# A change to a kernel

A Trainium2 kernel in raw Bass. Each change is traced through the code before it is run; then its result is given, and at the end why.

## The inputs

From the reference program:

~~~python
D_MODEL = 2048
BATCH = 1
SEQ = 256
DEPTH = 1
CHUNK = 64
Q_BLOCK = 128
MIX_WIDTH = D_MODEL
MLA_HEADS = 8
MLA_Q_RANK = 512
MLA_KV_RANK = 256
MLA_NOPE_DIM = 128
MLA_ROPE_DIM = 64
MLA_V_DIM = 128
FOX_HEADS = 8
FOX_HEAD_DIM = 128
D_FF = 5632
MACARON_WEIGHT = 0.5
ROPE_THETA = 10000.0
EPS = 1e-6
N_MOD = 9
FOX_WIDTH = FOX_HEADS * FOX_HEAD_DIM
IN_SIZES = (MLA_Q_RANK, MLA_KV_RANK, MLA_ROPE_DIM, FOX_WIDTH, FOX_WIDTH, FOX_WIDTH, FOX_HEADS)
IN_WIDTH = sum(IN_SIZES)
IN_OFFSETS = tuple(int(v) for v in np.cumsum(IN_SIZES)[:-1])
kernel_name = "hybrid_mla_fox_macaron_adaln_block"
_drawn_inputs = setup_inputs
def setup_inputs(seed: int = 0) -> dict:
    key = jax.random.key(seed)
    ks = jax.random.split(key, 32)
    f32 = jnp.float32
    L, D = DEPTH, D_MODEL
    def w(k, shape, fan_in, mult=1.0):
        return jax.random.normal(k, shape, f32) * (mult * fan_in ** -0.5)
    def gain(k, dim):
        return 1.0 + 0.05 * jax.random.normal(k, (L, dim), f32)
    return {
        "x": jax.random.normal(ks[0], (BATCH, SEQ, D), f32),
        "c": jax.random.normal(ks[1], (BATCH, D), f32),
        "w_ada": w(ks[2], (L, D, N_MOD * D), D, 0.5),
        "b_ada": 0.02 * jax.random.normal(ks[3], (L, N_MOD * D), f32),
        "g_ffn1_pre": gain(ks[4], D),
        "g_ffn1_post": gain(ks[5], D),
        "w1_gate": w(ks[6], (L, D, D_FF), D),
        "w1_up": w(ks[7], (L, D, D_FF), D),
        "w1_down": w(ks[8], (L, D_FF, D), D_FF),
        "g_mix_pre": gain(ks[9], D),
        "g_mix_post": gain(ks[10], D),
        "w_in": w(ks[11], (L, D, IN_WIDTH), D),
        "b_forget": jax.random.uniform(ks[12], (L, FOX_HEADS), f32, 1.0, 4.0),
        "g_q_a": gain(ks[13], MLA_Q_RANK),
        "w_uq": w(ks[14], (L, MLA_Q_RANK, MLA_HEADS * (MLA_NOPE_DIM + MLA_ROPE_DIM)), MLA_Q_RANK),
        "g_kv_a": gain(ks[15], MLA_KV_RANK),
        "w_ukv": w(ks[16], (L, MLA_KV_RANK, MLA_HEADS * (MLA_NOPE_DIM + MLA_V_DIM)), MLA_KV_RANK),
        "w_o": w(ks[17], (L, MIX_WIDTH, D), MIX_WIDTH),
        "g_ffn2_pre": gain(ks[18], D),
        "g_ffn2_post": gain(ks[19], D),
        "w2_gate": w(ks[20], (L, D, D_FF), D),
        "w2_up": w(ks[21], (L, D, D_FF), D),
        "w2_down": w(ks[22], (L, D_FF, D), D_FF),
    }
def setup_inputs(seed=0):
    import zlib
    import numpy as np
    out = dict(_drawn_inputs(seed))
    spreads = {}
    factors = {'g_ffn1_pre': 5.306,
     'g_ffn1_post': 6.992,
     'g_mix_pre': 3.447,
     'g_mix_post': 3.882,
     'g_q_a': 8.0,
     'g_kv_a': 6.447,
     'g_ffn2_pre': 5.647,
     'g_ffn2_post': 8.0}
    for name, (base, spread) in spreads.items():
        noise = np.random.default_rng([zlib.crc32(name.encode()), seed]).standard_normal(out[name].shape)
        drawn = base * np.exp(spread * noise) if base else spread * noise
        out[name] = __import__('jax').numpy.asarray(drawn.astype(out[name].dtype))
    for name, factor in factors.items():
        out[name] = (out[name] * factor).astype(out[name].dtype)
    return out
~~~

## The kernel

This version passes the check below. Parts that the changes do not touch are left out, as marked.

~~~python
from contextlib import ExitStack
import numpy as np
import concourse.bass as bass
from concourse import mybir
F32 = mybir.dt.float32
F32R = mybir.dt.float32r
BF16 = mybir.dt.bfloat16
ALU = mybir.AluOpType
ACT = mybir.ActivationFunctionType
AX_X = mybir.AxisListType.X
P = 128
SEQ = 256
TT = SEQ // P
D = 2048
KD = D // P
FF = 5632
Q_RANK, KV_RANK = 512, 256
NOPE, ROPE, DV = 128, 64, 128
# ... lines 19 to 21 left out
N_MOD = 9
IN_WIDTH = Q_RANK + KV_RANK + ROPE + 3 * HEADS * P + HEADS
NB = 512
# ... lines 25 to 42 left out
OPEN = 8
# ... lines 44 to 55 left out
class Block:
# ... lines 57 to 68 left out
    def half(self, u):
        return divmod(self.a + u, KD)
def make_plan():
# ... lines 72 to 93 left out
    tp, owner = {}, []
    def fills(name, n, by):
        tp[name] = len(owner)
        owner.extend((by * n)[:n])
    for f in ("1", "2"):
# ... lines 99 to 102 left out
        if f == "1":
            fills("modmix", 4, "va")
# ... lines 105 to 110 left out
    taken = [(o, owner[:n + 1].count(o)) for n, o in enumerate(owner)]
    return pl, tp, taken, order
def build(nc, A, const, out):
    pl, tp, taken, order = make_plan()
    ctx = ExitStack()
    with ctx:
        def sb(name, shape, dt=F32):
            return ctx.enter_context(nc.sbuf_tensor(name, shape, dt))
        def sem(name):
            return ctx.enter_context(nc.semaphore(name))
        mod = sb("mod", [P, N_MOD * KD])
        a_col = sb("a_col", [P, KD])
# ... lines 123 to 127 left out
        with nc.sbuf_tensor("raw", [P, RING, 2, NB], F32) as raw:
# ... lines 129 to 135 left out
        tmp = sb("tmp", [P, 2, NB])
        h_hi = sb("h_hi", [P, KD, SEQ], F32R)
        h_lo = sb("h_lo", [P, KD, SEQ], F32R)
        with ExitStack() as mix:
            def mx(name, shape, dt=F32):
                return mix.enter_context(nc.sbuf_tensor(name, shape, dt))
            qa_hi = mx("qa_hi", [P, Q_RANK // P, SEQ], F32R)
            qa_lo = mx("qa_lo", [P, Q_RANK // P, SEQ], F32R)
            ka_hi = mx("ka_hi", [P, KV_RANK // P, SEQ], F32R)
            ka_lo = mx("ka_lo", [P, KV_RANK // P, SEQ], F32R)
            fqk = mx("fqk", [P, 2 * HEADS, SEQ])
            fv = mx("fv", [P, TT, HEADS * P])
            v_mla = mx("v_mla", [P, TT, HEADS * DV])
            qnT = mx("qnT", [P, HEADS, SEQ])
            knT = mx("knT", [P, HEADS, SEQ])
            qrT = mx("qrT", [P, HEADS // 2, SEQ])
            krT = mx("krT", [P, 2, SEQ])
# ... lines 153 to 156 left out
            cumT = mx("cumT", [P, SEQ], BF16)
        chunk = SEQ
        with ExitStack() as start:
            start_acc = start.enter_context(nc.sbuf_tensor("start_acc", [P, 2, 2, NB], F32))
            start.enter_context(nc.sbuf_tensor("start_gap", [P, 8 * chunk], F32))
# ... lines 162 to 164 left out
        hid_hi = sb("hid_hi", [P, FF // P, SEQ], F32R)
        hid_lo = sb("hid_lo", [P, FF // P, SEQ], F32R)
# ... lines 167 to 192 left out
        tps = ctx.enter_context(nc.psum_tensor("tps", [P, 2, NB], F32))
# ... lines 194 to 205 left out
        t_full = sem("t_full")
        t_taken = {"v": sem("t_taken_v"), "a": sem("t_taken_a")}
        t_hi = sem("t_hi")
        h_ready = sem("h_ready")
# ... lines 210 to 224 left out
        chunk_scaled = sem("chunk_scaled")
        chunk_hi = sem("chunk_hi")
        chunk_lo = sem("chunk_lo")
        c_ready = sem("c_ready")
        gain_ready = sem("gain_ready")
# ... lines 230 to 260 left out
        XN = {"ffn1": 0, "mix": DB, "ffn2": 2 * DB}
        HR = {"ffn1": 0, "mix": 8, "qa": 16, "kv": 18, "ffn2": 19}
        TH = {}
        n_th = 0
        for k, n in (("mod1", 8), ("hid1", 2 * FB), ("modmix", 8), ("qa", 2), ("kv", 1), ("mod2", 8), ("hid2", 2 * FB)):
            TH[k] = n_th
            n_th += n
        XB = D // 2
        GATE = {"ffn1": 0, "mix": 1, "ffn2": 2}
        N_ATT = 2 * HEADS
        RUNS = {"gu1": [(b, 1) for b in range(OPEN_FF, FB)], "gu2": [(b, 1) for b in range(1, 5)] + [(5, FB - 5)]}
        def start_weight(w):
            for b in pl["pre"] + pl["gu1"]:
                if w < b.w_end:
# ... lines 275 to 281 stand in the diff
            if cp in (4, 5):
                return pair[(FIRST[name].g + 1) % 2][:, cp - 4, :]
            return tps[:, fill_of(name, cp) % 2, :]
        def fill_of(name, cp):
            return tp[name] + (cp if cp < 2 or name == "mod1" else cp - 4)
        def piece_full(name, cp):
            if 2 <= cp < 6:
                return turned, TURNED[name] + cp - 1
            return t_full, fill_of(name, cp) + 1
        def piece_scaled(name, cp):
            who = "va"[cp % 2]
            if 2 <= cp < 6:
                return scaled[who], TURNED[name] // 2 + cp // 2
            return t_taken[who], taken[fill_of(name, cp)][1]
# ... lines 296 to 301 left out
        def _(sp):
# ... lines 303 to 312 left out
            def stream(b, unit, i=0, per=0, per_w=0):
                for n, (kind, u) in enumerate(b.seq):
# ... lines 315 to 317 left out
                    else:
                        half, j = b.half(u)
                        load(b.r + n, ada[:, j, 2 * half:2 * half + 2, :])
# ... lines 321 to 327 left out
            def start_unit(w):
                turn, at, half = w // (2 * OPEN), w // 2 % OPEN, w % 2
                v = A["w1_up" if at % 2 else "w1_gate"].rearrange("(k p) n -> p k n", p=P)
                k, c0 = 4 * turn + 2 * half, at // 2 * NB
# ... lines 332 to 354 left out
            for f, gu, down in (("1", "gu1", "down1"), ("2", "gu2", "down2")):
# ... lines 356 to 360 left out
                for start, count in RUNS[gu]:
                    b = pl[gu][start]
                    if count == 1:
                        stream(b, gate_up(wg, wu, start))
                        continue
# ... lines 366 to 414 left out
        def _(act):
            def hi_unit(b, u, i=0, per=0, per_w=0, n=NB):
# ... lines 417 to 420 left out
                if b is pl["win"][1]:
                    act.wait_ge(forget_w_landed, 16)
                    nc.scalar.activation(w_hi[:, w % HI_RING, :, n:n + HEADS], forget[:, 2 * u:2 * u + 2, :], ACT.Copy)
                nc.scalar.activation(w_hi[:, w % HI_RING, :, 0:n], raw[:, r % RING, :, 0:n], ACT.Copy).then_inc(hi_ready, 1)
            def square_x(k, n):
# ... lines 426 to 431 left out
                nc.scalar.activation((tmp if n % 2 else s)[:, :, :].rearrange("p a b -> p (a b)"), x[:, t, c],
# ... lines 433 to 435 left out
            def normalise(k, tiles=(1,)):
                act.wait_ge(ref_ready, k + 1)
                for h in range(DB):
                    c = slice(h * NB, (h + 1) * NB)
                    for t in tiles:
                        nc.scalar.activation(y[:, t, c], x[:, t, c], ACT.Copy,
                                             scale=rstd[:, t:t + 1]).then_inc(xn_ready_a if t else xn_ready, 1)
            def root(k, width=D, t=slice(0, TT)):
                act.wait_ge(ms_ready, k + 1)
                nc.scalar.activation(rstd[:, t], total[:, t], ACT.Abs_reciprocal_sqrt, bias=eps[:],
                                     scale=1.0 / width).then_inc(rstd_ready, 1)
            def hi_piece(cp, dst):
                nc.scalar.activation(dst[:, 2 * cp:2 * cp + 2, :],
                                     tmp[:, cp % 2, :].rearrange("p (c t) -> p c t", c=2),
                                     ACT.Copy).then_inc(t_hi, 1)
            def hi_mod(name, cp, dst):
                act.wait_ge(t_taken["v"], taken[tp[name] + cp][1])
# ... lines 453 to 459 left out
            def act_piece(cp, name, h0, v):
                if cp % 2:
                    if cp > 1:
                        act.wait_ge(h_ready, h0 + cp - 1)
                    act.wait_ge(*piece_full(name, cp))
                    for c in range(2):
                        k, half = 2 * cp + c, slice(c * SEQ, (c + 1) * SEQ)
                        ins = nc.scalar.activation(tmp[:, cp % 2, half], piece_bank(name, cp)[:, half], ACT.Identity,
                                                   bias=mod[:, v * KD + k:v * KD + k + 1], scale=a_col[:, k:k + 1])
                    ins.then_inc(piece_scaled(name, cp)[0], 1)
                if cp == 0:
                    act.wait_ge(chunk_scaled, CHUNK0[name])
                    nc.scalar.activation(h_hi[:, 0, :], tmp[:, 0, 0:SEQ], ACT.Copy).then_inc(chunk_hi, 1)
                    act.wait_ge(*piece_scaled(name, cp))
                    nc.scalar.activation(h_hi[:, 1, :], tmp[:, 0, SEQ:], ACT.Copy).then_inc(t_hi, 1)
                    return
                act.wait_ge(*piece_scaled(name, cp))
                hi_piece(cp, h_hi)
            def modulate_piece(cp, h0, v):
                t0 = tp["mod1"]
                if cp > 1:
                    act.wait_ge(h_ready, h0 + cp - 1)
                act.wait_ge(t_full, t0 + cp + 1)
                act.wait_ge(gain_ready, cp // 2 + 1)
                for c in range(2):
                    k, half = 2 * cp + c, slice(c * SEQ, (c + 1) * SEQ)
                    ins = nc.scalar.activation(tmp[:, cp % 2, half], tps[:, (t0 + cp) % 2, half], ACT.Identity,
                                               bias=mod[:, v * KD + k:v * KD + k + 1], scale=a_col[:, k:k + 1])
                ins.then_inc(t_taken["a"], 1)
                act.wait_ge(t_taken["a"], taken[t0 + cp][1])
                hi_piece(cp, h_hi)
            def silu(b, i=0, per_w=0, per_g=0, t_prev=None, per_t=0, w=8):
                act.wait_ge(w_used, plus(b.w + w, i, per_w))
                if t_prev is not None:
                    act.wait_ge(t_full, plus(t_prev, i, per_t))
# ... lines 495 to 497 left out
            def hi_hid(t0, c0, i=0, per_t=0):
                for k in range(2):
                    act.wait_ge(t_full, plus(t0 + k + 1, i, per_t))
                    nc.scalar.activation(hid_hi[:, bass.ds(c0 + 2 * k, 2), :],
                                         tps[:, (t0 + k) % 2, :].rearrange("p (c t) -> p c t", c=2),
                                         ACT.Copy).then_inc(t_hi, 1)
            def gate_row(dst, t0, j0, n):
                for j in range(n):
                    act.wait_ge(t_full, t0 + j + 1)
                    nc.scalar.activation(dst[:, (j0 + j) * NB:(j0 + j + 1) * NB], tps[:, (t0 + j) % 2, :],
                                         ACT.Copy).then_inc(t_taken["a"], 1)
# ... lines 509 to 514 left out
            def branch_end(b, k_y, half, k_x=None, following=None):
                warm_root()
                for t in range(TT):
                    if t == 0:
                        act.wait_ge(half_used, half)
# ... lines 520 to 543 left out
            act.dma_start(fz[:, 0, 0, :], A["b_forget"].rearrange("(o h) -> o h", o=1).to_broadcast([P, HEADS])).then_inc(forget_landed, 16)
            act.wait_ge(c_landed, 16)
            nc.scalar.activation(c_col[:, 1, :], c_col[:, 0, :], ACT.Silu).then_inc(c_ready, 1)
            for n in range(4):
                square_x(N_X0, n)
            root(N_X0)
            act.wait_ge(cols_full, 1)
            normalise(N_X0, (0, 1))
            def start_hi(w):
                b, u = start_weight(w)
                hi_unit(b, u)
            def put_back(v):
                act.drain()
                for t in range(TT):
# ... lines 558 to 564 stand in the diff
            start_hi(3)
            for v in range(4 * OPEN):
                turn, at = v // OPEN, v % OPEN
                if v < 4 * OPEN - 2:
                    start_hi(2 * v + 4)
                    start_hi(2 * v + 5)
                if turn < 3:
                    act.wait_ge(w_used, 2 * v + 2)
                    for t in range(TT):
                        ins = nc.scalar.activation(partial(v)[:, t, :], pair[v % 2][:, t, :], ACT.Copy)
                    ins.then_inc(evac[v % 2], 1)
                elif at % 2 == 0:
                    t0 = tp["hid1"] + at
                    if at:
# ... lines 579 to 584 left out
                if turn < 3 and at == OPEN - 2:
                    for cp in (2 * turn + 2, 2 * turn + 3):
                        modulate_piece(cp, HR["ffn1"], 0)
            for f, gu, down in (("1", "gu1", "down1"), ("2", "gu2", "down2")):
                first = pl[gu][0]
                if f == "2":
                    normalise(N_XM)
                    modulate("mod2", HR["ffn2"], 6, first)
# ... lines 593 to 611 left out
                for n, b in enumerate(pl[down]):
                    for u in range(22):
                        if n == 0 and u < 2:
                            continue
# ... lines 616 to 624 left out
                modulate("modmix", HR["mix"], 3, win[0])
                def stage(b, dst, scale=1.0):
                    act.wait_ge(w_used, b.w_end)
                    for t in range(TT):
                        ins = nc.scalar.activation(dst(t), pair[b.g % 2][:, t, :], ACT.Copy, scale=scale)
# ... lines 630 to 638 left out
                for n in range(1, 8):
                    for u in range(8):
# ... lines 641 to 644 left out
                        if (n, u) == (4, 2):
                            act.wait_ge(fz_v, 1)
                            nc.scalar.activation(fz[:, 3], fz[:, 2], ACT.Exp, scale=-1.0).then_inc(fz_a, 1)
# ... lines 648 to 650 left out
                        if (n, u) == (6, 1):
                            act.wait_ge(sel_landed, 16 * 4)
                            nc.scalar.activation(sel_b[:], sel[:], ACT.Copy, scale=-FOX_SCALE).then_inc(sel_ready, 1)
# ... lines 654 to 684 left out
                for n in range(1, N_ATT + 6):
                    m = n - 6
                    if m >= 0:
                        act.wait_ge(o_full, m + 1)
                        nc.scalar.activation(h_hi[:, (m + HEADS) % N_ATT, :], mps[:, m % 2, 0:SEQ],
                                             ACT.Copy).then_inc(ohi_ready, 1)
                    m = n - 1
                    if m < N_ATT:
# ... lines 693 to 696 left out
                        if m >= 4:
                            act.wait_ge(t_full, tp["pt"] + m - 3)
                        for t in range(TT):
                            k0, k1 = (0, P) if t == 0 else (P, 3 * P)
                            ins = nc.scalar.activation(prob[:, m % 4, k0:k1], bank[:, k0:k1], ACT.Exp,
                                                       bias=nbias[:, m % 2, t:t + 1], scale=-1.0,
# ... lines 703 to 705 left out
                    if 0 <= m < N_ATT:
                        act.wait_ge(t_full, tp["pt"] + m + 1)
                        if m >= 2:
                            act.wait_ge(o_full, m - 1)
                        nc.scalar.activation(probT[:, m % 2, :], tps[:, (tp["pt"] + m) % 2, 0:3 * P],
                                             ACT.Copy).then_inc(t_taken["a"], 1)
# ... lines 712 to 715 left out
                for n, b in enumerate(wo):
                    for u in range(8):
                        if n == 0 and u < 5:
                            continue
# ... lines 720 to 724 left out
        def _(dve):
            def lo_unit(b, u, i=0, per=0, per_w=0, n=NB):
                r, w = b.r_of(u), b.w + u
                dve.wait_ge(hi_ready, plus(w + 1, i, per_w))
                if b is pl["win"][1]:
                    nc.vector.tensor_tensor(w_lo[:, r % RING, :, n:n + HEADS], forget[:, 2 * u:2 * u + 2, :],
                                            w_hi[:, w % HI_RING, :, n:n + HEADS], ALU.subtract)
                nc.vector.tensor_tensor(w_lo[:, r % RING, :, 0:n], raw[:, r % RING, :, 0:n],
                                        w_hi[:, w % HI_RING, :, 0:n], ALU.subtract).then_inc(raw_used, 1)
            def ada_unit(b, n, a):
                r, (half, j) = b.r + n, b.half(a)
                dve.wait_ge(raw_landed[r % RING], landed(r))
                into = acc[:, 0:2, :]
                if j == 0:
                    if not any(2 * half == first for first, _, _ in GROUPS):
# ... lines 740 to 750 left out
            def row_sums(q):
# ... lines 752 to 756 left out
                nc.vector.tensor_reduce(part_sum[:, at:at + 4 * DB], acc[:, 2, :].rearrange("p (b j) -> p b j", j=32),
                                        AX_X, ALU.add).then_inc(part_ready, 1)
# ... lines 759 to 781 left out
            def mod_columns(g):
# ... lines 783 to 785 left out
                nc.vector.tensor_tensor(mod[:, c], mps[:, 0, 0:DB * (end - first)], col[:, c], ALU.add).then_inc(mod_ready, 1)
            def power(k, width, columns, t=slice(0, TT)):
# ... lines 788 to 792 left out
                if columns > 1:
                    nc.vector.tensor_reduce(total[:, t], ssq[:, t, 0:columns], AX_X, ALU.add).then_inc(ms_ready, 1)
# ... lines 795 to 797 left out
                nc.vector.tensor_scalar(ms[:, t], total[:, t], 1.0 / width, EPS, ALU.mult, ALU.add)
                dve.drain()
            def refine(k, t=slice(0, TT)):
                dve.wait_ge(rstd_ready, k + 1)
                r, v, m = rstd[:, t], newton[:, t], ms[:, t]
                nc.vector.scalar_tensor_tensor(v, r, -0.5, r, ALU.mult, ALU.mult)
                dve.drain()
                nc.vector.tensor_tensor(v, v, m, ALU.mult)
                dve.drain()
                nc.vector.scalar_tensor_tensor(r, v, 1.5, r, ALU.add, ALU.mult).then_inc(ref_ready, 1)
                dve.drain()
            def normalise_tile0(h):
                c = slice(h * NB, (h + 1) * NB)
                nc.vector.tensor_scalar(y[:, 0, c], x[:, 0, c], rstd[:, 0:1], None, ALU.mult).then_inc(xn_ready, 1)
            def lo_piece(th, cp, dst_hi, dst_lo):
                dve.wait_ge(t_hi, TH[th] + cp + 1)
                nc.vector.tensor_tensor(dst_lo[:, 2 * cp:2 * cp + 2, :],
                                        tmp[:, cp % 2, :].rearrange("p (c t) -> p c t", c=2),
                                        dst_hi[:, 2 * cp:2 * cp + 2, :], ALU.subtract).then_inc(h_ready, 1)
            def scale_piece(t0, cp, gain, shift):
                dve.drain()
                dve.wait_ge(t_full, t0 + cp + 1)
                for c in range(2):
                    k, half = 2 * cp + c, slice(c * SEQ, (c + 1) * SEQ)
                    out, bank = tmp[:, cp % 2, half], tps[:, (t0 + cp) % 2, half]
                    if shift is None:
                        ins = nc.vector.tensor_scalar(out, bank, gain[:, k:k + 1], None, ALU.mult)
                    else:
                        ins = nc.vector.tensor_scalar(out, bank, gain[:, k:k + 1], shift[:, k:k + 1],
                                                      ALU.mult, ALU.add)
                ins.then_inc(t_taken["v"], 1)
            def modulate(name, shift, b):
                def scale(cp):
                    dve.drain()
                    dve.wait_ge(*piece_full(name, cp))
                    for c in range(2):
                        k, half = 2 * cp + c, slice(c * SEQ, (c + 1) * SEQ)
                        ins = nc.vector.tensor_scalar(tmp[:, cp % 2, half], piece_bank(name, cp)[:, half],
                                                      a_col[:, k:k + 1], shift[:, k:k + 1], ALU.mult, ALU.add)
                        if k == 0:
                            ins.then_inc(chunk_scaled, 1)
                    ins.then_inc(piece_scaled(name, cp)[0], 1)
                def lo(cp):
                    lo_piece(name, cp, h_hi, h_lo)
                def lo_first():
                    dve.wait_ge(chunk_hi, CHUNK0[name])
                    nc.vector.tensor_tensor(h_lo[:, 0, :], tmp[:, 0, 0:SEQ], h_hi[:, 0, :], ALU.subtract).then_inc(chunk_lo, 1)
                    dve.wait_ge(t_hi, TH[name] + 1)
                    nc.vector.tensor_tensor(h_lo[:, 1, :], tmp[:, 0, SEQ:], h_hi[:, 1, :], ALU.subtract).then_inc(h_ready, 1)
# ... lines 847 to 850 left out
                scale(0)
                lo_first()
                normalise_tile0(DB - 1)
                scale(2)
# ... lines 855 to 858 left out
                scale(4)
# ... lines 860 to 862 left out
                scale(6)
# ... lines 864 to 869 left out
            def gain_columns(v, pre):
                nc.vector.scalar_tensor_tensor(a_col[:], mod[:, (v + 1) * KD:(v + 2) * KD], 1.0,
                                               col[:, pre:pre + KD], ALU.add, ALU.mult)
                dve.drain()
                return mod[:, v * KD:(v + 1) * KD]
            def gate_columns(v, post, weight):
                nc.vector.scalar_tensor_tensor(g_col[:], mod[:, v * KD:(v + 1) * KD], weight,
                                               col[:, post:post + KD], ALU.mult, ALU.mult).then_inc(gate_ready, 1)
            def hidden(b, i=0, per_w=0, per_g=0):
# ... lines 879 to 881 left out
                for t in range(TT):
                    ins = nc.vector.tensor_tensor(s[:, t, :], s[:, t, :], pair[g % 2][:, t, :], ALU.mult)
                ins.then_inc(evac[g % 2], 1)
            def lo_hid(t0, th0, c0, i=0, per_t=0):
                for k in range(2):
                    dve.wait_ge(t_hi, plus(th0 + k + 1, i, per_t))
                    nc.vector.tensor_tensor(hid_lo[:, bass.ds(c0 + 2 * k, 2), :],
                                            tps[:, (t0 + k) % 2, :].rearrange("p (c t) -> p c t", c=2),
                                            hid_hi[:, bass.ds(c0 + 2 * k, 2), :],
                                            ALU.subtract).then_inc(t_taken["v"], 1)
            def evac_y(b, k, blk, gate, gate_fill, tiles=range(TT)):
                dve.wait_ge(t_taken["a"], taken[gate_fill][1])
                c = slice(blk * NB, (blk + 1) * NB)
                for t in tiles:
                    dve.wait_ge(sq_ready, SQ[k] + 2 * blk + t + 1)
                    ins = nc.vector.tensor_tensor(y[:, t, c], pair[b.g % 2][:, t, :], gate[:, c], ALU.mult)
                if t == TT - 1:
                    ins.then_inc(evac[b.g % 2], 1)
            def branch_end(b, k, gate, gate_fill, following=None):
                dve.wait_ge(t_taken["a"], taken[gate_fill][1])
                last = slice((DB - 1) * NB, DB * NB)
                for t in range(TT):
                    of_t = slice(t, t + 1)
                    power(k + t, D, DB, of_t)
                    ins = nc.vector.tensor_tensor(y[:, t, last], pair[b.g % 2][:, t, :], gate[:, last], ALU.mult)
# ... lines 907 to 910 left out
                    for h in range(D // width):
                        c = slice(h * width, (h + 1) * width)
                        nc.vector.scalar_tensor_tensor(x[:, t, c], y[:, t, c], rstd[:, of_t], x[:, t, c],
                                                       ALU.mult, ALU.add).then_inc(x_ready, 1)
                    if following is not None:
                        lo_unit(following, t)
            pre = pl["pre"][0]
# ... lines 918 to 921 left out
            def small_tiles():
                dve.wait_ge(small_landed, SMALL)
                nc.vector.tensor_copy(msk[:, 0, :], ident)
                for q in range(DB):
                    nc.vector.tensor_reduce(gather[:, q, 32 * q:32 * q + 32], ident.rearrange("p (g i) -> p i g", i=32), AX_X, ALU.add)
                nc.vector.tensor_scalar(msk[:, 1:3, :], y[:, 0, 2 * P:4 * P].rearrange("p (m q) -> p m q", m=2),
                                        -1.0, None, ALU.mult)
# ... lines 929 to 931 left out
            for n in range(KD):
                if n in BY_PE:
                    continue
# ... lines 935 to 941 left out
            def quarter_columns(e):
                dve.wait_ge(start_sum, e + 1)
                k = slice(DB * e, DB * (e + 1))
                of = lambda v: v[:, 0:2 * KD].rearrange("p (v k) -> p v k", v=2)[:, :, k]
                if e == 0:
                    sums = mps[:, 0, :].rearrange("p (v k n) -> p v k n", v=2, k=DB)[:, :, :, 0]
                else:
                    sums = ada_sum[:, :].rearrange("p (v k) -> p v k", v=2)
                    for v in range(2):
                        nc.vector.tensor_reduce(ada_sum[:, v * DB:(v + 1) * DB],
                                                mps[:, v, :].rearrange("p (c k) -> p c k", c=DB), AX_X, ALU.add)
                    dve.drain()
                nc.vector.tensor_tensor(of(mod), sums, of(col), ALU.add)
                dve.drain()
                nc.vector.scalar_tensor_tensor(a_col[:, k], mod[:, KD:2 * KD][:, k], 1.0,
# ... lines 957 to 963 stand in the diff
                    continue
# ... lines 965 to 976 stand in the diff
            lo_piece("mod1", 7, h_hi, h_lo)
            for n, b in enumerate(pl["gu1"][:OPEN_FF]):
                run(b, {3: lambda: hidden(pl["gu1"][n - 1])} if n else None, start=0 if n else 1)
                if n:
                    lo_hid(tp["hid1"] + 2 * (n - 1), TH["hid1"] + 2 * (n - 1), 4 * (n - 1))
            for f, gu, down in (("1", "gu1", "down1"), ("2", "gu2", "down2")):
                first, th = pl[gu][0], TH["hid" + f]
                pre_v = 0 if f == "1" else 6
                if f == "2":
                    power(N_XM, D, 2)
                    refine(N_XM)
                    modulate("mod2", shift, first)
                for start, count in RUNS[gu]:
                    before, b, at = pl[gu][start - 1], pl[gu][start], 2 * (start - 1)
# ... lines 991 to 1001 left out
                lo_unit(b0, 0)
                lo_unit(b0, 1)
# ... lines 1004 to 1018 left out
                shift = gain_columns(3, G_PRE["mix"])
# ... lines 1020 to 1023 left out
                modulate("modmix", shift, win[0])
                def take_qa():
                    b = win[0]
                    refine(N_QA)
                    for t in range(TT):
                        ins = nc.vector.tensor_scalar(y[:, t, 0:Q_RANK], pair[b.g % 2][:, t, :], rstd[:, t:t + 1],
                                                      None, ALU.mult)
                    ins.then_inc(evac[b.g % 2], 1)
                def take_kv():
# ... lines 1033 to 1036 left out
                    nc.vector.tensor_tensor(fz[:, 1], bank[:, :, KV_RANK + ROPE:KV_RANK + ROPE + HEADS],
                                            fz[:, 0, 0:1, :].to_broadcast([P, TT, HEADS]), ALU.add)
                    refine(N_KV)
                    for t in range(TT):
                        ins = nc.vector.tensor_scalar(y[:, t, Q_RANK:Q_RANK + KV_RANK], bank[:, t, 0:KV_RANK],
                                                      rstd[:, t:t + 1], None, ALU.mult)
                    ins.then_inc(evac[b.g % 2], 1)
                    dve.drain()
                    nc.vector.scalar_tensor_tensor(fz[:, 2], fz[:, 1], -1.0, fz[:, 1], ALU.mult,
                                                   ALU.max).then_inc(fz_v, 1)
                def rotate(x1, x2, o1, o2, cos, sin, shape):
                    dve.drain()
                    size = shape[1] * shape[2]
                    part = [tmp[:, k // 2, (k % 2) * size:(k % 2 + 1) * size].rearrange("p (a b) -> p a b", a=shape[1])
                            for k in range(4)]
                    for k, (u, v) in enumerate(((x1, cos), (x2, sin), (x1, sin), (x2, cos))):
                        nc.vector.tensor_tensor(part[k], u, v, ALU.mult)
                    dve.drain()
                    nc.vector.tensor_tensor(o1, part[0], part[1], ALU.subtract)
                    return nc.vector.tensor_tensor(o2, part[2], part[3], ALU.add)
                half = ROPE // 2
                cos = cst[:, C_COS:C_COS + TT * half].rearrange("p (t e) -> p t e", t=TT)
                sin = cst[:, C_SIN:C_SIN + TT * half].rearrange("p (t e) -> p t e", t=TT)
                def copy_fill(n, dst, rows=P, width=2):
                    dve.wait_ge(t_full, n + 1)
                    src = tps[0:rows, n % 2, 0:width * SEQ]
                    if width > 1:
                        src = src.rearrange("p (c t) -> p c t", c=width)
                    nc.vector.tensor_copy(dst, src).then_inc(t_taken["v"], 1)
                def before_unit(n, u):
                    if u == 2 and n == 4:
                        dve.wait_ge(t_full, tp["kpe"] + 1)
                        for k, rows in enumerate((slice(0, ROPE), slice(ROPE, P))):
                            ins = nc.vector.tensor_copy(krT[rows, k, :], tps[rows, tp["kpe"] % 2, 0:SEQ])
                        ins.then_inc(t_taken["v"], 1)
# ... lines 1072 to 1078 left out
                    if (n, u) == (2, 4):
                        lo_piece("qa", 0, qa_hi, qa_lo)
# ... lines 1081 to 1083 left out
                    if (n, u) == (2, 6):
                        lo_piece("qa", 1, qa_hi, qa_lo)
# ... lines 1086 to 1089 left out
                    if (n, u) == (3, 4):
                        lo_piece("kv", 0, ka_hi, ka_lo)
                    if (n, u) == (3, 5):
                        rotate(kpe[:, 0, :, 0:half], kpe[:, 0, :, half:ROPE], kpe[:, 1, :, 0:half], kpe[:, 1, :, half:ROPE],
                               cos, sin, [P, TT, half])
# ... lines 1095 to 1101 left out
                    if (n, u) == (4, 5):
                        dve.wait_ge(fz_a, 1)
                        nc.vector.tensor_scalar(fz[:, 3], fz[:, 3], 1.0, None, ALU.add).then_inc(fz_v, 1)
                    if (n, u) == (5, 4):
                        dve.wait_ge(fz_a, 2)
                        for part in range(3):
                            ins = nc.vector.scalar_tensor_tensor(lf[:, :, part * 32:part * 32 + HEADS], fz[:, 1], 0.0,
                                                                 fz[:, 4], ALU.min, ALU.subtract)
                        ins.then_inc(fz_v, 1)
                    if (n, u) == (6, 3):
                        dve.wait_ge(cum_full, 1)
                        whole, left = tmp[:, 0, 0:SEQ], tmp[:, 0, SEQ:2 * SEQ]
                        nc.vector.tensor_copy(whole, mps[:, 1, 0:SEQ])
# ... lines 1115 to 1117 left out
                        nc.vector.tensor_tensor(left, whole, cumT[:], ALU.subtract)
# ... lines 1119 to 1122 left out
                        nc.vector.tensor_tensor(cumT[64:96, :], left[64:96, :], cumT[64:96, :],
                                                ALU.subtract).then_inc(cum_ready, 1)
# ... lines 1125 to 1127 left out
                lo_unit(uq[0], 0)
                lo_unit(uq[0], 1)
                for b in uq[1:]:
                    lo_unit(b, 0)
                    lo_unit(b, 1)
                def rotate_q(t):
                    q = q_rope[:, t, :].rearrange("p (h e) -> p h e", h=HEADS)
                    q1, q2 = q[:, :, 0:half], q[:, :, half:ROPE]
                    c, d = (v[:, t:t + 1, :].to_broadcast([P, HEADS, half]) for v in (cos, sin))
                    rotate(q1, q2, q1, q2, c, d, [P, HEADS, half]).then_inc(rot_ready, 1)
                lo_unit(ukv[0], 0)
                lo_unit(ukv[1], 0)
                dve.wait_ge(evac[uq[0].g % 2], uq[0].g // 2 + 1)
                rotate_q(0)
                lo_unit(ukv[2], 0)
                rotate_q(1)
                lo_unit(ukv[3], 0)
                for k in range(2):
                    copy_fill(tp["qr"] + k, qrT[:, 2 * k:2 * k + 2, :])
                for n in range(N_ATT + 6):
# ... lines 1148 to 1157 left out
                    if 0 <= m < N_ATT:
# ... lines 1159 to 1161 left out
                        for t in range(TT):
                            k0, k1 = (0, P) if t == 0 else (P, 3 * P)
                            ins = nc.vector.tensor_scalar(prob[:, m % 4, k0:k1], prob[:, m % 4, k0:k1],
                                                          rinv[:, m % 2, t:t + 1], None, ALU.mult)
                        ins.then_inc(prob_ready, 1)
                    if n == N_ATT + 2:
                        gate_columns(5, G_POST["mix"], 1.0)
                    m = n - 6
                    if 0 <= m < N_ATT:
                        o = (m + HEADS) % N_ATT
                        dve.wait_ge(ohi_ready, m + 1)
                        nc.vector.tensor_tensor(h_lo[:, o, :], mps[:, m % 2, 0:SEQ], h_hi[:, o, :],
                                                ALU.subtract).then_inc(o_ready, 1)
# ... lines 1175 to 1185 left out
                shift = gain_columns(6, G_PRE["ffn2"])
                branch_end(wo[-1], N_YM, gate_mix, tp["gatemix"] + DB - 1, pl["gu2"][0])
        @block.tensor
        def _(pe):
# ... lines 1190 to 1205 left out
            def first_unit(b, name):
                w, r = b.w, b.r
                pe.wait_ge(raw_used, r + 1)
                for kk in range(2):
                    wh, wl = w_hi[:, w % HI_RING, kk, :], w_lo[:, r % RING, kk, :]
                    o = [pair[b.g % 2][:, t, :] for t in range(TT)]
                    hi = [h_hi[:, kk, t * P:(t + 1) * P] for t in range(TT)]
                    lo = [h_lo[:, kk, t * P:(t + 1) * P] for t in range(TT)]
                    if kk == 0:
                        pe.wait_ge(chunk_hi, CHUNK0[name])
                    else:
                        pe.wait_ge(t_hi, TH[name] + 1)
                    for t in range(TT):
                        nc.tensor.matmul(o[t], hi[t], wh, start=kk == 0, stop=False)
                        nc.tensor.matmul(o[t], hi[t], wl, start=False, stop=False)
# ... lines 1221 to 1227 stand in the diff
            def turned_unit(b, u, rhs_hi, rhs_lo, k0, g, first, last):
                w, r = b.w + u, b.r_of(u)
                pe.wait_ge(raw_used, r + 1)
                for kk in range(2):
                    hi, lo = rhs_hi[:, k0 + kk, :], rhs_lo[:, k0 + kk, :]
                    for c in range(NB // P):
                        o = pair[g % 2][:, c // 2, c % 2 * SEQ:(c % 2 + 1) * SEQ]
                        at = slice(c * P, (c + 1) * P)
                        wh, wl = w_hi[:, w % HI_RING, kk, at], w_lo[:, r % RING, kk, at]
                        nc.tensor.matmul(o, wh, hi, start=first and kk == 0 and c % 2 == 0, stop=False,
                                         skip_group_check=True)
                        nc.tensor.matmul(o, wh, lo, start=False, stop=False, skip_group_check=True)
                        ins = nc.tensor.matmul(o, wl, hi, start=False, stop=last and kk == 1, skip_group_check=True)
                ins.then_inc(w_used, 1)
# ... lines 1242 to 1254 left out
            def fill_free(n):
                if n >= 2:
                    who, count = taken[n - 2]
                    pe.wait_ge(t_taken[who], count)
            def transposes(n, parts, free=True):
                if free:
                    fill_free(n)
                for k, src in enumerate(parts):
                    rows = src.shape[1]
                    ins = nc.tensor.transpose(tps[0:rows, n % 2, k * P:(k + 1) * P], src, ident)
                ins.then_inc(t_full, 1)
# ... lines 1266 to 1270 left out
            def turn_ahead(name, k, u, m):
                for cp in ((0, 1, 2, 3), (4, 5), (6, 7))[u] if u < 3 else ():
                    if not 2 <= cp < 6:
                        turn_x(fill_of(name, cp) - cp, k, cp)
                        continue
# ... lines 1276 to 1297 left out
            def start_columns(e):
# ... lines 1299 to 1302 left out
                pe.wait_ge(gain_ready, e)
# ... lines 1304 to 1327 left out
            def gate_up(b, i=0, per=0, per_w=0, per_g=0, ready=None, after=None, ahead=None):
                for u in range(16):
# ... lines 1330 to 1334 left out
                    if ready is not None and u == 0:
                        first_unit(b, "mod2")
                        continue
                    if ready is not None and u < 8:
                        pe.wait_ge(h_ready, ready + u + 1)
                    unit(b, u, h_hi, h_lo, 2 * (u % 8), g, u % 8 == 0, u % 8 == 7, i, per, per_w)
# ... lines 1341 to 1349 left out
            pe.wait_ge(setup, 1)
            start_turn(7)
            start_turn(10)
            turn_x(tp["mod1"], XN["ffn1"], 0)
            turn_x(tp["mod1"], XN["ffn1"], 1)
            start_turn(13)
            keep_warm(6)
            start_columns(0)
            keep_warm(16)
            for v in range(4 * OPEN):
                turn, at = v // OPEN, v % OPEN
                if turn == 0:
                    bank_free(v)
                else:
# ... lines 1364 to 1369 stand in the diff
                if turn < 3 and at == 1:
                    for cp in (2 * turn + 2, 2 * turn + 3):
                        turn_x(tp["mod1"], XN["ffn1"], cp)
                if turn < 3 and at == OPEN - 2:
                    start_columns(turn + 1)
                if turn == 3 and at % 2 == 0 and at:
                    pe.wait_ge(evac[1], v // 2)
                    turn_s(tp["hid1"] + at - 2)
            for f, gu, down in (("1", "gu1", "down1"), ("2", "gu2", "down2")):
                first, t0 = pl[gu][0], tp["hid" + f]
                by_v = sum(who == "v" for who, _ in taken[:t0])
                if f == "2":
                    pe.wait_ge(mod_ready, 4)
                    keep_warm(66)
                    gate_up(first, ready=HR["ffn2"], ahead=lambda u: turn_ahead("mod2", XN["ffn2"], u, 4))
                pe.wait_ge(t_taken["a"], taken[t0 - 1][1])
                for start, count in RUNS[gu]:
                    before, b, at = pl[gu][start - 1], pl[gu][start], 2 * (start - 1)
                    with pe.Fori(0, count) as i:
                        def turn_last():
                            pe.wait_ge(evac[(before.g + 1) % 2], (before.g + 1) // 2 + 1 + i)
                            pe.wait_ge(t_taken["v"], by_v + at + i * 2)
# ... lines 1392 to 1399 left out
                who, count = taken[tp["hidlast" + f] + 1]
                for n, b in enumerate(pl[down]):
                    bank_free(b.g)
                    for u in range(18 if n == DB - 1 else 22):
                        if n == 0 and u == 20:
                            pe.wait_ge(t_taken[who], count)
# ... lines 1406 to 1415 left out
                for n, b in enumerate(win):
                    bank_free(b.g)
                    for u in range(8):
                        if n == 0:
                            turn_ahead("modmix", XN["mix"], u, 3)
                            if u == 0:
                                first_unit(b, "modmix")
                                continue
                            pe.wait_ge(h_ready, HR["mix"] + u + 1)
                        if 2 <= n <= 5:
                            turned_unit(b, u, h_hi, h_lo, 2 * u, b.g, u == 0, u == 7)
                        else:
                            unit(b, u, h_hi, h_lo, 2 * u, b.g, u == 0, u == 7,
                                 n=KV_RANK + ROPE + HEADS if n == 1 else NB)
                        if n and u == (7 if n <= 3 else 5):
# ... lines 1431 to 1443 left out
                            if n == 5:
                                pe.wait_ge(fz_v, 3)
                                nc.tensor.matmul(mps[:, 1, 0:P], lf[:, 0, :], tri, start=True, stop=True)
                                nc.tensor.matmul(mps[:, 1, P:SEQ], lf[:, 0, :], ones, start=True, stop=False)
                                nc.tensor.matmul(mps[:, 1, P:SEQ], lf[:, 1, :], tri, start=False,
                                                 stop=True).then_inc(cum_full, 1)
                uq, ukv, wo = pl["uq"], pl["ukv"], pl["wo"]
                pe.wait_ge(h_ready, HR["kv"] + 1)
# ... lines 1452 to 1494 left out
                def outputs(m):
                    pe.wait_ge(t_taken["a"], taken[tp["pt"] + m][1])
# ... lines 1497 to 1506 left out
                    nc.tensor.matmul(o[:, P:SEQ], v[0], pt[:, P:2 * P], start=True, stop=False)
                    nc.tensor.matmul(o[:, P:SEQ], v[1], pt[:, 2 * P:3 * P], start=False, stop=True).then_inc(o_full, 1)
# ... lines 1509 to 1511 left out
                def wo_unit(b, u):
                    unit(b, u, h_hi, h_lo, rows_of_wo(u), b.g, u == 0, u == 7)
                for n in range(N_ATT + 5):
                    if n < N_ATT:
                        if n == 2:
                            pe.wait_ge(evac[ukv[3].g % 2], ukv[3].g // 2 + 1)
                        if n == HEADS:
                            who, count = taken[tp["qr"] + 1]
                            pe.wait_ge(t_taken[who], count)
# ... lines 1521 to 1532 left out
                gate_rows("mix", tp["gatemix"])
                for n, b in enumerate(wo):
# ... lines 1535 to 1540 left out
                    if n == DB - 1:
                        skewed_units(b, h_hi, h_lo, rows_of_wo)
# ... lines 1543 to 1546 left out
def constants():
# ... lines 1548 to 1555 left out
    half = ROPE // 2
# ... lines 1557 to 1591 left out
~~~

## The check

Each version is built for the chip and then run in the instruction-level simulator with its race detector on. The run must end, and the outputs must be finite and agree with the reference within bounds. A version can fail by a data race, a semaphore race, a deadlock, NaN or inf, wrong values, a read of memory that it has not written, or a refusal by the build. The simulator fills memory that was never written with NaN and refuses most reads of bytes that still belong to an earlier tile.

## Change 1, to the kernel above

~~~diff
--- before.py
+++ after.py
@@ -275,7 +275,8 @@
                     return b, w - b.w
         FIRST = {"modmix": pl["win"][0], "mod2": pl["gu2"][0]}
         TURNED = {"modmix": 0, "mod2": 4}
-        CHUNK0 = {"modmix": 1, "mod2": 2}
+        CHUNK0 = {"mod1": 1, "modmix": 2, "mod2": 3}
+        ROWS = {"mod1": HR["ffn1"], "modmix": HR["mix"], "mod2": HR["ffn2"]}
         def piece_bank(name, cp):
             if cp in (2, 3):
                 return mps[:, cp - 2, :]
@@ -558,7 +559,14 @@
                     ins = nc.scalar.activation(pair[v % 2][:, t, :], partial(v)[:, t, :], ACT.Copy)
                 ins.then_inc(restored, 1)
             start_hi(0)
-            modulate_piece(0, HR["ffn1"], 0)
+            act.wait_ge(t_full, tp["mod1"] + 1)
+            act.wait_ge(gain_ready, 1)
+            nc.scalar.activation(tmp[:, 0, 0:SEQ], tps[:, tp["mod1"] % 2, 0:SEQ], ACT.Identity,
+                                 bias=mod[:, 0:1], scale=a_col[:, 0:1]).then_inc(chunk_scaled, 1)
+            act.wait_ge(chunk_scaled, CHUNK0["mod1"])
+            nc.scalar.activation(h_hi[:, 0, :], tmp[:, 0, 0:SEQ], ACT.Copy).then_inc(chunk_hi, 1)
+            act.wait_ge(t_taken["a"], taken[tp["mod1"]][1])
+            nc.scalar.activation(h_hi[:, 1, :], tmp[:, 0, SEQ:], ACT.Copy).then_inc(t_hi, 1)
             start_hi(1)
             modulate_piece(1, HR["ffn1"], 0)
             start_hi(2)
@@ -957,7 +965,15 @@
                                                col[:, G_PRE["ffn1"]:G_PRE["ffn1"] + KD][:, k],
                                                ALU.add, ALU.mult).then_inc(gain_ready, 1)
                 dve.drain()
+            lo_unit(pre, 0)
             quarter_columns(0)
+            dve.wait_ge(chunk_scaled, CHUNK0["mod1"])
+            nc.vector.tensor_scalar(tmp[:, 0, SEQ:], tps[:, tp["mod1"] % 2, SEQ:2 * SEQ], a_col[:, 1:2], mod[:, 1:2],
+                                    ALU.mult, ALU.add).then_inc(t_taken["a"], 1)
+            dve.wait_ge(chunk_hi, CHUNK0["mod1"])
+            nc.vector.tensor_tensor(h_lo[:, 0, :], tmp[:, 0, 0:SEQ], h_hi[:, 0, :], ALU.subtract).then_inc(chunk_lo, 1)
+            dve.wait_ge(t_hi, TH["mod1"] + 1)
+            nc.vector.tensor_tensor(h_lo[:, 1, :], tmp[:, 0, SEQ:], h_hi[:, 1, :], ALU.subtract).then_inc(h_ready, 1)
             for kind, n in woven(WOVEN):
                 if kind == "A":
                     start_ada(KD + n)
@@ -965,12 +981,13 @@
                 turn, place = divmod(n, 2 * OPEN)
                 if place == 1 and turn:
                     quarter_columns(turn)
-                lo_unit(pre, n)
+                if n:
+                    lo_unit(pre, n)
                 if place == 1 and turn:
                     lo_piece("mod1", 2 * turn, h_hi, h_lo)
                     lo_piece("mod1", 2 * turn + 1, h_hi, h_lo)
-                if turn == 0 and place < 2:
-                    lo_piece("mod1", place, h_hi, h_lo)
+                if n == 1:
+                    lo_piece("mod1", 1, h_hi, h_lo)
             quarter_columns(3)
             run(pl["gu1"][0], stop=1)
             lo_piece("mod1", 6, h_hi, h_lo)
@@ -1221,7 +1238,7 @@
                     if kk == 0:
                         pe.wait_ge(chunk_lo, CHUNK0[name])
                     else:
-                        pe.wait_ge(h_ready, HR[name[3:] if name == "modmix" else "ffn2"] + 1)
+                        pe.wait_ge(h_ready, ROWS[name] + 1)
                     for t in range(TT):
                         ins = nc.tensor.matmul(o[t], lo[t], wh, start=False, stop=False)
                 ins.then_inc(w_used, 1)
@@ -1364,6 +1381,9 @@
                     pe.wait_ge(restored, v - OPEN + 1)
                 for half in range(2):
                     b, u = start_weight(2 * v + half)
+                    if v == 0 and half == 0:
+                        first_unit(b, "mod1")
+                        continue
                     if at == 0:
                         pe.wait_ge(h_ready, HR["ffn1"] + 2 * turn + half + 1)
                     unit(b, u, h_hi, h_lo, 4 * turn + 2 * half, v, turn == 0 and half == 0, half == 1, added=turn > 0)
~~~

### Trace

1. The diff, hunk by hunk.
- Hunk 1: `CHUNK0` gains `"mod1": 1` and shifts `modmix` to 2 and `mod2` to 3. A new `ROWS` maps names to `HR` values.
- Hunk 2 (ScalarE): `modulate_piece(0, ...)` is replaced. ScalarE scales `tps[:, bank, 0:SEQ]` into `tmp[:, 0, 0:SEQ]` (`chunk_scaled`), copies `h_hi[:, 0, :]` (`chunk_hi`), waits on `t_taken["a"]`, then copies `h_hi[:, 1, :]` (`t_hi`).
- Hunk 3 (VectorE): `lo_unit(pre, 0)` moves ahead of `quarter_columns(0)`. VectorE scales `tps[:, bank, SEQ:2*SEQ]` into `tmp[:, 0, SEQ:]`, increments `t_taken["a"]`, and writes `h_lo[:, 0]` (`chunk_lo`) and `h_lo[:, 1]` (`h_ready`).
- Hunk 4 (VectorE): the loop skips `lo_unit(pre, 0)` and `lo_piece("mod1", 0)`.
- Hunk 5 (TensorE): `first_unit` waits on `ROWS[name] + 1`.
- Hunk 6 (TensorE): unit v=0, half=0 runs through `first_unit(b, "mod1")`.

2. Counts of the chunk semaphores. `mod1` adds one increment each to `chunk_scaled` (ScalarE), `chunk_hi` (ScalarE) and `chunk_lo` (VectorE). `modmix` then brings each to 2 and `mod2` to 3, matching the new `CHUNK0`. `ROWS` gives 0, 8 and 19, so `modmix` waits for `h_ready` 9 and `mod2` for 20, as the old expression gave; `mod1` waits for 1. `t_hi`, `h_ready` and `t_taken["a"]` each still get one increment for piece 0. All totals agree.

3. The PSUM bank of piece 0. `tps` is `[P, 2, NB]` fp32, so `tps[:, tp["mod1"] % 2, :]` is 512 fp32, one 2 KiB bank, and both halves lie in it. The Trainium skill's "PSUM — Partial Sum Buffer" states that ScalarE and VectorE on one bank and quadrant at once collide, read against read and on disjoint columns included. Can the two reads overlap? The ScalarE read of columns 0:256 carries `.then_inc(chunk_scaled, 1)` on the activation itself, so it fires at completion. The VectorE read of columns 256:512 follows `dve.wait_ge(chunk_scaled, CHUNK0["mod1"])`, value 1. That wait serialises the two.

4. TensorE write before the VectorE read. VectorE has no `t_full` wait of its own here. ScalarE waited `t_full >= tp["mod1"] + 1` before the activation that raises `chunk_scaled`, so the order is carried through that chain. For reuse, `fill_free` of fill `tp["mod1"] + 2` waits for `taken[tp["mod1"]]` on `t_taken["a"]`, now raised by the VectorE read, which is the last reader of the bank. Piece 1 uses the other bank and `tmp[:, 1]`.

5. Scalar operands. VectorE reads `a_col[:, 1:2]` and `mod[:, 1:2]`, which `quarter_columns(0)` wrote on VectorE with a closing `dve.drain()`. ScalarE reads `mod[:, 0:1]` and `a_col[:, 0:1]` after `gain_ready >= 1`, as `modulate_piece` did with `cp // 2 + 1 = 1`. The new `tensor_scalar` has one PSUM tensor input, two fp32 pointer scalars and an SBUF fp32 output, which is legal.

6. `t_taken["a"]` now has two incrementing engines: VectorE for piece 0, ScalarE for piece 1 onward. Can the wait for `taken[tp["mod1"]][1]` be met by the wrong increment? ScalarE makes its piece 1 increment only after passing `act.wait_ge(t_taken["a"], taken[tp["mod1"]][1])`, which no ScalarE increment of `mod1` can satisfy beforehand. So the VectorE increment precedes the piece 1 increment, and the TensorE wait in `fill_free` sees them in a fixed order. The key "a" for `mod1` follows from the old `modulate_piece`, which waited on `t_taken["a"]` for `taken[t0 + cp][1]`. The fills ahead of `mod1` in the plan, if any, are in lines left out.

7. `chunk_scaled` also has two incrementers: ScalarE gives 1, VectorE gives 2 and 3 in `scale(0)`. VectorE passes its own wait for value 1 long before its `modmix` increment, which fixes the order of 1 and 2. The ScalarE wait for 1 sits directly after its own increment, and the value-2 increment depends on later `chunk_hi` progress that comes behind that wait.

8. `tmp[:, 0]` traffic. Half 0: ScalarE writes, waits `chunk_scaled >= 1`, reads for `h_hi[:, 0]`; VectorE reads after `chunk_hi >= 1`. Half 1: VectorE writes, ScalarE reads after `t_taken["a"]`, VectorE reads after `t_hi >= TH["mod1"] + 1 = 1`, a wait that lies downstream of its own write's completion. The next writer is `modulate_piece(2)`, which waits `h_ready >= 0 + 2 - 1 = 1`. That increment rides on the `h_lo[:, 1]` instruction, while the read of half 0 is the VectorE instruction before it, in the same pattern as `lo_first`; the skill's PSUM page gives VectorE a strict FIFO queue, so the earlier read is the first to run. An earlier user of `tmp` is `square_x` on ScalarE, whose dump precedes `root`, `normalise` and the transposes that raise `t_full`, so the VectorE write to half 1 is behind it through `chunk_scaled`.

9. The moved `lo_unit(pre, 0)`. It waits `hi_ready >= w + 1`, raised by `start_hi(0)`. ScalarE reaches `start_hi(0)` after `root(N_X0)`, `cols_full` and `normalise` (`ref_ready`). Could VectorE now block ahead of something these need? `quarter_columns(0)` gives only `gain_ready`, and ScalarE waits for that after `start_hi(0)`. `refine(N_X0)` and the first ada loop fall in lines 918 to 941, partly left out; the printed woven loop shows no `refine`. The waits inside `hi_unit` are left out. One consequence is that `raw_used` for unit 0 fires earlier relative to `start_ada` items that `woven` may place before unit 0; the order of `WOVEN` and the ring numbering are left out, so this cannot be followed. In the printed lines `w_lo` and `raw` are indexed by `r_of`, and the TensorE wait is `raw_used >= r + 1`; whether ada units share that count is not printed.

10. TensorE, v=0. `bank_free(0)` runs, then `first_unit` with `b, u = start_weight(0)`, u=0, so `w = b.w`, `r = b.r`. kk=0 waits `chunk_hi >= 1`, then `chunk_lo >= 1`; kk=1 waits `t_hi >= 1`, then `h_ready >= 1`, which replaces the skipped wait. It writes `pair[b.g % 2]` where the old call passed g = v = 0; the value of `pl["pre"][0].g` is set in lines left out. `start=kk == 0` opens each tile's group as `turn == 0 and half == 0` did; half 1 accumulates with `h_ready >= 2` and closes. `w_used` gets one increment, as from `unit`.

11. Cycle test. TensorE: `turn_x` pieces 0 and 1, `start_columns(0)` raises `start_sum`. VectorE: `lo_unit`, `quarter_columns(0)` raises `gain_ready`. ScalarE: `chunk_scaled`, `chunk_hi`. VectorE: `t_taken["a"]`. ScalarE: `t_hi`. VectorE: `chunk_lo`, `h_ready`. TensorE consumes `chunk_hi`, `chunk_lo`, `t_hi` and `h_ready` after `start_columns(0)`. The chain runs forward only. Then `start_hi(1)`, `modulate_piece(1)`, and at n=1 `lo_unit(pre, 1)` with `lo_piece("mod1", 1)` bring `h_ready` to 2. Later turns are untouched.

12. Weighing. No printed line gives an unordered access, an ambiguous wait or a cycle. The riskiest new access is the VectorE read of the `tps` bank that ScalarE also reads, closed by `dve.wait_ge(chunk_scaled, CHUNK0["mod1"])`. Residual risks are the `raw_used` order after the moved `lo_unit` and the two-engine `t_taken["a"]`. The forecast is a pass.

Verdict before the run: it passes the check (chance of passing: 72 in 100).

### Result

The version passed the check. It also gave the right result on a Trainium2 chip.

## Why change 1 passed

A near version failed with a data race:

~~~text
PsumBankConflict: PSUM bank conflict (core 0): DVE READ(tps) and the earlier Activation READ(tps) both use PSUM bank 4, partitions 0-31, and nothing orders them: the earlier instruction is Activation instruction #24 and engine DVE is only synchronized with Activation instructions through #23.
Prior Instruction I-1867 : ACT Activation wait:S[gain_ready]>=1 out=[dt.float32@tmp_set:[[1024, 128], [1, 256]]] in=[dt.float32@tps_set:[[1024, 128], [1, 256]], dt.float32@mod_set:[[144, 128], [1, 1]], dt.float32@a_col_set:[[16, 128], [1, 1]], 0] func=ActivationFunctionType.Identity  update:S[chunk_scaled]++1
[cut]
~~~

From that version to this one:

~~~diff
--- before.py
+++ after.py
@@ -968,5 +968,5 @@
             lo_unit(pre, 0)
             quarter_columns(0)
-            dve.wait_ge(t_full, tp["mod1"] + 1)
+            dve.wait_ge(chunk_scaled, CHUNK0["mod1"])
             nc.vector.tensor_scalar(tmp[:, 0, SEQ:], tps[:, tp["mod1"] % 2, SEQ:2 * SEQ], a_col[:, 1:2], mod[:, 1:2],
                                     ALU.mult, ALU.add).then_inc(t_taken["a"], 1)
~~~

The change splits the scaling of `mod1` piece 0 over two engines that read one PSUM bank. `tps` is `[P, 2, NB]` fp32 with `NB = 512`, so `tps[:, tp["mod1"] % 2, :]` is 2 KiB per partition, one bank. ScalarE reads columns `0:SEQ`, VectorE reads `SEQ:2 * SEQ`.

The rule comes from the Trainium skill's "PSUM — Partial Sum Buffer": two engines on one bank and quadrant at once collide, two reads included, even on disjoint columns. The message agrees with it.

The near version had VectorE wait on `t_full` at `tp["mod1"] + 1`. That orders the read behind the TensorE transposes only. ScalarE starts from `t_full` and `gain_ready`, and VectorE itself raises `gain_ready` in `quarter_columns(0)` just before its read, so both reads are released together. The message names the pair: the DVE read of `tps` and I-1867, the Identity activation that waits on `gain_ready>=1` and updates `chunk_scaled`, on bank 4; DVE was synchronised through Activation #23, and that activation is #24.

`dve.wait_ge(chunk_scaled, CHUNK0["mod1"])` waits for 1, which that activation posts on completion. It also keeps the order behind TensorE, since `act.wait_ge(t_full, tp["mod1"] + 1)` precedes the activation. The version also gave the right result on a chip; no chip run of the near version is shown.

The trace in hindsight. Step 3 decided it: it found both halves in one bank and closed the overlap with the `chunk_scaled` wait, the line the near version lacked. Step 4 carried the `t_full` order through it.

Step 8 supported the reuse of `tmp[:, 0, 0:SEQ]` by FIFO start order and likeness to `lo_first`, short of a completion order. Steps 6, 9 and 10 rested on left-out lines: the earlier fills, `WOVEN`, the waits of `hi_unit`, `pl["pre"][0].g`. The pass settles for the check the `raw_used` order after the moved `lo_unit`, the two-engine `t_taken["a"]` and the bank of `first_unit`.

To carry over. When the evacuation of one PSUM fill is split between ScalarE and VectorE, check whether the two column ranges share a 2 KiB bank and quadrant. If they do, the second reader must be ordered behind the first read, as here by a wait on a semaphore posted by the first reader's instruction, because a common wait on the TensorE producer leaves the two reads unordered.
